# A change to a kernel

A Trainium2 kernel in raw Bass. Each change is traced through the code before it is run; then its result is given, and at the end why.

## The inputs

From the reference program:

~~~python
D_MODEL = 1024
BATCH = 1
SEQ = 256
DEPTH = 1
D_MIX = D_MODEL
LRU_WIDTH = D_MIX // 4
LRU_BLOCKS = 4
LRU_CONV = 4
LRU_C = 8.0
HG_HEADS = 4
HG_DK = 64
HG_DV = 64
HG_CHUNK = 64
ATT_HEADS = 8
ATT_HD = 64
MOBA_BLOCK = 256
MOBA_TOPK = 3
Q_BLOCK = 64
D_FF = 4 * D_MODEL
EPS = 1e-6
NEG = -1e30
TINY = 1e-30
SPLITS = (LRU_WIDTH, LRU_WIDTH,
          HG_HEADS * HG_DK, HG_HEADS * HG_DK, HG_HEADS * HG_DV, HG_HEADS * HG_DV,
          ATT_HEADS * ATT_HD, ATT_HEADS * ATT_HD, ATT_HEADS * ATT_HD)
D_IN = sum(SPLITS)
D_OUT_CAT = LRU_WIDTH + HG_HEADS * HG_DV + ATT_HEADS * ATT_HD
GLA_HEADS = 4
GLA_DK = 128
GLA_DV = 256
GLA_RANK = 16
GLA_TAU = 16.0
GLA_CHUNK = 64
GLA_QK = GLA_HEADS * GLA_DK
GLA_V = GLA_HEADS * GLA_DV
SGU_GROUPS = 8
SGU_CH = D_MODEL // SGU_GROUPS
SGU_W = SGU_GROUPS * SGU_CH
SGU_CHUNK = 128
PEER_HEADS = 8
PEER_NKEYS = 128
PEER_NEXP = PEER_NKEYS * PEER_NKEYS
PEER_DQ = 256
PEER_TOPK = 16
PEER_BLOCK = 128
IN_WIDTH = sum(IN_SIZES)
def setup_inputs(seed=0):
    out = dict(first_inputs(seed))
    for name, value in second_inputs(seed + 1).items():
        if name != "x":
            out[name + "_2"] = value
    return out
def setup_inputs(seed=0):
    import zlib
    import numpy as np
    out = dict(_drawn_inputs(seed))
    spreads = {}
    factors = {'lru_ba': 8.0,
     'lru_bx': 8.0,
     'hg_norm_w': 4.724,
     'lru_out_norm': 2.936,
     'b_ada_2': 4.011,
     'norm1_w_2': 8.0,
     'b_alpha_2': 8.0,
     'gla_norm_w_2': 8.0,
     'sgu_ln_w_2': 8.0,
     'sgu_ln_b_2': 8.0,
     'sgu_b_2': 8.0,
     'norm2_w_2': 8.0,
     'peer_w_q_2': 8.0,
     'peer_keys1_2': 8.0,
     'peer_keys2_2': 8.0,
     'peer_down_2': 8.0,
     'peer_up_2': 8.0,
     'final_norm_w_2': 2.818}
    for name, (base, spread) in spreads.items():
        noise = np.random.default_rng([zlib.crc32(name.encode()), seed]).standard_normal(out[name].shape)
        drawn = base * np.exp(spread * noise) if base else spread * noise
        out[name] = __import__('jax').numpy.asarray(drawn.astype(out[name].dtype))
    for name, factor in factors.items():
        out[name] = (out[name] * factor).astype(out[name].dtype)
    return out
~~~

## The kernel

This version passes the check below. Parts that the changes do not touch are left out, as marked.

~~~python
import concourse.bass as bass
from concourse import mybir
from concourse.alu_op_type import AluOpType as ALU
from contextlib import ExitStack
import numpy as np
F32 = mybir.dt.float32
F32R = mybir.dt.float32r
U32 = mybir.dt.uint32
BF16 = mybir.dt.bfloat16
ACT = mybir.ActivationFunctionType
AX = mybir.AxisListType
P = 128
D = 1024
T = 256
TT = T // P
KC = D // P
EPS = 1e-6
TINY = 1e-30
NEXP_ROWS = 128
R = 4
N_IN_F, N_IN_M, N_WOUT, N_FFN, N_IN2_F, N_IN2_M, N_WOUT2, N_WQ, N_PEER = 8, 8, 8, 32, 8, 48, 8, 16, NEXP_ROWS
T_IN_F = 0
T_IN_M = T_IN_F + N_IN_F
T_IN_QK = T_IN_M + N_IN_M
T_WOUT = T_IN_QK + N_IN_F
T_FFN = T_WOUT + N_WOUT
T_IN2_F = T_FFN + 2 * N_FFN
T_IN2_M = T_IN2_F + N_IN2_F
T_WOUT2 = T_IN2_M + N_IN2_M
# ... lines 30 to 36 left out
ADA_IN_FFN = 12
GROUPS = ["mix_T", "in_M", "y_T", "wout", "mlp_T", "ffn", "in2_T", "m_sv", "m_su", "m_v", "m_r",
# ... lines 39 to 42 left out
def acc_freed(group, bank):
    before = GROUPS[:GROUPS.index(group)]
    if not before or group == "peer":
        return None
    if group == "in_M":
        return (("turned_lo", turn("mix", 4, 1)), ("gy_done", 1), ("ri_done", 1), ("ld_done", 1))[bank]
    if group == "wout":
# ... lines 50 to 60 stand in the diff
def acc_filled(group, bank):
    before = GROUPS[:GROUPS.index(group)]
    return sum(4 if g in TRANSPOSES else 3 for g in before) + bank + 1
# ... lines 64 to 83 stand in the diff
def scaled_at(name, n):
    return 2 * SCALED.index(name) + n
def squared(name, n=2):
    return 2 * SQUARES.index(name) + n
def rooted(name):
    return ROOTS.index(name) + 1
# ... lines 90 to 96 left out
    def sync(self):
        self.eng.wait_ge(self.sem, self.n)
def build(nc, x, stream, ada, cols, rows, lru_w, hgmask, causal, alibi, iota, walr, wup, sguw, keys, out):
    ctx = ExitStack()
    with ctx:
        def sb(name, shape, dt=F32):
            return ctx.enter_context(nc.sbuf_tensor(name, shape, dt))
        sems = {}
        def S(name):
            if name not in sems:
                sems[name] = ctx.enter_context(nc.semaphore(name))
            return sems[name]
# ... lines 109 to 116 stand in the diff
        xs = sb("xs", [P, TT * D])
        ident = sb("ident", [P, P])
        col = sb("col", [P, NCOLS])
        st = sb("st", [P, 64])
        mod = sb("mod", [P, 32])
        arena = sb("arena", [P, 32768])
        xres = xs[:, :].rearrange("p (a d) -> p a d", a=TT)
# ... lines 124 to 131 left out
        def take(n, *dims):
            a = arena[:, top[0]:top[0] + n]
            top[0] += n
            assert top[0] <= 32768, top[0]
            if len(dims) == 2:
                a = a.rearrange("p (a b) -> p a b", a=dims[0])
            if len(dims) == 3:
                a = a.rearrange("p (a b c) -> p a b c", a=dims[0], b=dims[1])
            return a
        xn = take(2048, TT, D)
        xg = take(2048, KC, T)
        tmp = take(1024)
        ones = take(128)
        neghalf, sil, one = st[:, 48:56], st[:, 56:64], st[:, 46:47]
        gate1 = take(1024)
# ... lines 147 to 154 left out
        tiny = take(16)
# ... lines 156 to 159 left out
        att = take(1024, 8, P)
# ... lines 161 to 171 left out
        qk = take(2048, 8, T)
# ... lines 173 to 175 left out
        def ada_sum(g):
            if g in (0, 1, 8, 9):
                return gate2[:, (g % 2) * 512:(g % 2 + 1) * 512]
            if g >= 10:
                return tmp[:, (g % 2) * 512:(g % 2 + 1) * 512]
            return ada_late[:, (g - 2) * 512:(g - 1) * 512]
        hkf, hqf, h1f, h2f = (t_.rearrange("p a b -> p (a b)") for t_ in (hk, hq, h1, h2))
        AT = take(1536, 12, P)
        go = take(2048, TT, D)
# ... lines 185 to 188 left out
        wal = take(128, KC, 16)
        wupt = t1.rearrange("p a b -> p (a b)")[0:16, 0:512]
# ... lines 191 to 196 stand in the diff
        ky = take(256, 2, P)
        scs = take(4096, 32, P)
# ... lines 199 to 210 left out
        tiu = take(256, 16, 16)
        t1f = take(256, 16, 16)
# ... lines 213 to 224 stand in the diff
        def tot_copy(h):
            return h1f if h == 1 else h2f[:, TOT_AT[h]:TOT_AT[h] + 512 // h]
        def c_(name, j=None, n=1):
            a, b = COLS[name]
            return col[:, a:b] if j is None else col[:, a + j:a + j + n]
        def s_(k, n=2):
            return st[:, 2 * k:2 * k + n]
        in2_sq = st[:, 40:44]
        SS = dict(mix=0, lru=1, att=2, mlp=3, fin=4, n1=5, sgm=6, sgv=7, n2=8, last=9, sgs=10)
        RS_AT = 12
        raw_full = [S(f"raw_full{s}") for s in range(R)]
        ada_full = [S(f"ada_full{s}") for s in range(R)]
        hi_done, lo_done, tile_used = S("hi_done"), S("lo_done"), S("tile_used")
        acc_ready = S("acc_ready")
# ... lines 239 to 241 left out
        def _(sp):
            def tile(slot, row, free):
                if free is not None:
                    sp.wait_ge(lo_done, free)
                sp.dma_start(raw[:, slot, :], stream[bass.ds(row, P), :]).then_inc(raw_full[slot], 16)
# ... lines 247 to 279 left out
            first = ADA_IN_FFN + R + 26
            with sp.Fori(0, 6) as i:
                for u in range(R):
                    for n in (first + 2 * u, first + 2 * u + 1):
                        tile(n % R, i * (2 * R * P) + n * P, i * (2 * R) + (n - R + 1))
                    n = ADA_IN_FFN + R + u
                    ada_tile(n, i * (R * P) + n * P, i * R + (n - R + 1))
            for n in range(first + 48, T_IN2_F + 8):
                tile(n % R, n * P, n - R + 1)
            sp.wait_ge(S("fin_done"), 2)
            sp.wait_ge(S("ada_cols"), 8)
            sp.dma_start(wal.rearrange("p a b -> p (a b)"), walr).then_inc(S("consts2_in"), 16)
            sp.dma_start(wupt, wup).then_inc(S("consts2_in"), 16)
            sp.dma_start(rw.rearrange("p a b -> p (a b)"), rows[:, 2 * D:4 * D].to_broadcast([P, 2 * D]))\
                .then_inc(S("consts2_in"), 16)
            sp.dma_start(sgw.rearrange("p a b -> p (a b)"), sguw).then_inc(S("consts2_in"), 16)
            sp.dma_start(gla_w, rows[:, D:2 * D].to_broadcast([P, D])).then_inc(S("consts2_in"), 16)
            sp.dma_start(caus, causal).then_inc(S("consts2_in"), 16)
            with sp.Fori(0, (T_WOUT2 + 4 - T_IN2_F - 8) // R) as i:
                for u in range(R):
                    tile(u, i * (R * P) + (T_IN2_F + 8 + u) * P, i * R + (T_IN2_F + 8 - R + u + 1))
            sp.wait_ge(S("go_done"), 1)
            for n in range(ADA_FIRST, ADA_FIRST + R):
                ada_tile(n)
            for n in range(T_WOUT2 + 4, T_WOUT2 + 8):
                tile(n % R, n * P, n - R + 1)
            for n in range(ADA_FIRST + R, ADA_FIRST + R + 2):
                ada_tile(n)
            for n in range(T_WQ, T_WQ + 8):
# ... lines 309 to 311 left out
                if n == T_WQ + 2:
                    sp.wait_ge(S("ada_rows"), 2)
                    sp.dma_start(gate2, rows[:, 6 * D:7 * D].to_broadcast([P, D])).then_inc(S("gate2_b"), 16)
            sp.wait_ge(S("unturned"), scaled_at("wq", 2))
# ... lines 316 to 338 left out
        def _(pool):
# ... lines 340 to 343 left out
            def los(a, b):
                with pool.Fori(0, (b - a) // R) as i:
                    for u in range(R):
                        lo((a + u) % R, i * R + (a + u + 1))
                for n in range(b - (b - a) % R, b):
                    lo(n % R, n + 1)
            own = Steps(pool, S("pool_steps"))
            def rs(name, tt=None):
                a = 2 * (RS_AT + SS[name])
                return st[:, a:a + 2] if tt is None else st[:, a + tt:a + tt + 1]
            def root(sem, count, total, dst, scale):
                pool.wait_ge(sem, count)
                own(nc.gpsimd.tensor_scalar(dst, total, scale, EPS, ALU.mult, ALU.add))
                own.sync()
                nc.gpsimd.tensor_tensor(dst, dst, neghalf[:, 0:dst.shape[-1]], ALU.pow).then_inc(S("roots"), 1)
# ... lines 359 to 368 left out
            root(S("hg_ss"), 1, hss, hrs, 1.0 / 64)
            lo(T_WOUT % R, T_WOUT + 1)
# ... lines 371 to 382 stand in the diff
            los(T_IN2_M + 40 + R - 1, T_WQ + 1)
            root(S("squares"), squared("wq", 1), s_(SS["n2"])[:, 0:1], rs("n2", 0), 1.0 / D)
            lo((T_WQ + 1) % R, T_WQ + 2)
            root(S("squares"), squared("wq", 2), s_(SS["n2"])[:, 1:2], rs("n2", 1), 1.0 / D)
            pool.wait_ge(S("unturned"), scaled_at("wq", 2))
# ... lines 388 to 396 left out
                nc.gpsimd.tensor_tensor(dst, dst, neghalf[:, 0:1], ALU.pow).then_inc(S("roots"), 1)
        @block.scalar
        def _(act):
            def hi(slot, group, used):
                act.wait_ge(raw_full[slot], group * 16 + 16)
                if used is not None:
                    act.wait_ge(tile_used, used)
                nc.scalar.activation(whi[:, slot, :], raw[:, slot, :], ACT.Copy).then_inc(hi_done, 1)
            def his(a, b):
                with act.Fori(0, (b - a) // R) as i:
                    for u in range(R):
                        hi((a + u) % R, i + (a + u) // R, i * R + (a + u + 1 - R))
                upper_of(b - (b - a) % R, b)
            def upper_of(a, b):
                for n in range(a, b):
                    hi(n % R, n // R, n + 1 - R)
            own = Steps(act, S("act_steps"))
            def rs(name, tt):
                a = 2 * (RS_AT + SS[name]) + tt
                return st[:, a:a + 1]
            def sums(src, tt, n, scratch, dst, done):
                nc.scalar.activation(scratch[:, tt, 0:n], src, ACT.Square, accum_out=dst[:, tt:tt + 1])\
                    .then_inc(done, 1)
            def halves(b):
                return [(2 * b + j, bank[b][:, j * T:(j + 1) * T]) for j in range(2)]
            def upper(group, gains=None, first=0, banks=range(4)):
                for b in banks:
                    act.wait_ge(acc_ready, acc_filled(group, b))
                    if gains is None:
                        last = nc.scalar.activation(xh[:, 2 * b:2 * b + 2, :],
                                                    bank[first + b][:, :].rearrange("p (a t) -> p a t", a=2), ACT.Copy)
# ... lines 428 to 433 stand in the diff
                    act.wait_ge(acc_ready, acc_filled(group, 2 * pair + 1))
                    for k, src in halves(2 * pair + 1):
                        own(nc.scalar.activation(src, src, ACT.Identity, scale=gains[:, k:k + 1], bias=shifts[:, k:k + 1]))
                    act.wait_ge(S("affine"), n_affine + pair + 1)
                    own.sync()
                    for b in (2 * pair, 2 * pair + 1):
                        nc.scalar.activation(xh[:, 2 * b:2 * b + 2, :],
                                             bank[b][:, :].rearrange("p (a t) -> p a t", a=2), ACT.Copy)\
                            .then_inc(S("turned_hi"), 1)
# ... lines 443 to 566 left out
            def unit(slot, used, n):
# ... lines 568 to 572 left out
                nc.scalar.activation(w_, u_, ACT.Square).then_inc(S("ffn_act"), 1)
            def units(base, count):
# ... lines 575 to 582 left out
                with act.Fori(0, (count - 2) // 2) as j:
                    for u in range(2):
                        unit(u, j * 4 + (base + 4 + 2 * u), j * 2 + (3 + u))
                        his_of(j, 2 + u)
# ... lines 587 to 602 stand in the diff
                        act.wait_ge(acc_ready, acc_filled(group, b))
                    else:
                        act.wait_ge(tile_used, tiles_end)
                    extra = {} if sum_to is None else dict(accum_out=sum_to[:, b:b + 1])
# ... lines 607 to 615 stand in the diff
                nc.scalar.activation(xn[:, tt, :], msv[:, tt, :], ACT.Square, bias=s_(SS["sgm"])[:, tt:tt + 1],
                                     accum_out=s_(SS["sgv"])[:, tt:tt + 1]).then_inc(S("squares"), 1)
# ... lines 618 to 622 left out
            nc.scalar.activation(t1, t1, ACT.Ln, bias=1.0).then_inc(S("z_ln"), 1)
# ... lines 624 to 626 left out
            nc.scalar.activation(t3, t1, ACT.Exp, scale=-1.0 / 16).then_inc(S("g_dec"), 1)
# ... lines 628 to 658 left out
            act.wait_ge(S("roots"), rooted("wq0"))
            act.wait_ge(S("squares"), squared("wq", 1))
            nc.scalar.activation(xn[:, 0, :], xres[:, 0, :], ACT.Copy, scale=rs("n2", 0)).then_inc(S("unturned"), 1)
            act.wait_ge(S("x3_done"), 4)
            sums(xres[:, 1, :], 1, D, xn, s_(SS["n2"]), S("squares"))
            upper_of(T_WQ + 2, T_WQ + R)
            act.wait_ge(S("gain_set"), 2)
            upper_shifted("wq_T", gain[:, 8:16], mod[:, 16:24], 2)
            his(T_WQ + R, T_PEER + R)
            act.wait_ge(S("spilled"), 32)
            def expert_units(c, i):
                k = i * R if i is not None else 0
                act.wait_ge(tile_used, k + (T_PEER + c + 1))
# ... lines 672 to 707 left out
            act.wait_ge(S("weighted"), 2 + N_PEER)
# ... lines 709 to 713 left out
            for b in range(4):
                act.wait_ge(S("x4_done"), b + 1)
                at = (b // 2, slice((b % 2) * 512, (b % 2 + 1) * 512))
                nc.scalar.activation(last_sq[:, at[0], at[1]], xres[:, at[0], at[1]], ACT.Square,
# ... lines 718 to 724 stand in the diff
                        pe.wait_ge(S("turned_lo"), turn(turned, 4, k // 2 + 1))
                    h_, l_ = whi[:, slot, k * P:(k + 1) * P], wlo[:, slot, k * P:(k + 1) * P]
# ... lines 727 to 732 stand in the diff
                pe.wait_ge(lo_done, count)
                start = start or group is not None
                for b in banks:
                    tt, half = b // 2, b % 2
# ... lines 737 to 744 left out
                    if used and b == banks[-1]:
                        last.then_inc(tile_used, 1)
                    elif final:
                        last.then_inc(acc_ready, 1)
            def m_group(a, group, turned=None, before=lambda k: None, within={}):
                for k in range(KC):
# ... lines 751 to 753 left out
                    def part(**kw):
                        m_tile((a + k) % R, a + k + 1, xh[:, k, :], xl[:, k, :], group if k == 0 else None,
                               final=(k == KC - 1), **kw)
# ... lines 757 to 762 left out
            def m_group_by_halves(a, group, twice, turned=None, before_last=lambda: None):
                def tile(k, **kw):
                    m_tile((a + k) % R, a + k + 1, xh[:, k, :], xl[:, k, :], final=(k == KC - 1), **kw)
                for k in range(KC):
                    if turned and k % 2 == 0:
                        pe.wait_ge(S("turned_lo"), turn(turned, 4, k // 2 + 1))
                    if k < KC - twice:
                        tile(k, group=group if k == 0 else None)
                    else:
                        tile(k, banks=(0, 1), used=False)
                for k in range(KC - twice, KC):
# ... lines 774 to 779 stand in the diff
                        pe.wait_ge(S(f"x_in{tt}"), 16)
                    elif name == "mlp":
                        pe.wait_ge(S("x1_done"), 2 * tt + 2)
                    else:
                        pe.wait_ge(S("unturned"), scaled_at(name, tt + 1))
# ... lines 785 to 841 left out
                f_tile(n % R, n + 1, bank[4 + n % 2][:, 0:T], None if n else "mix")
# ... lines 843 to 846 left out
            m_group(T_IN_M, "in_M",
                    before=lambda k: level_scores(k - 1) if k else None, within={KC - 1: lambda: level_scores(7)})
            def ada_columns(g):
                pe.wait_ge(ada_used, 4 * (g + 1))
                for j in range(4):
                    last = nc.tensor.matmul(bank[7][:, 4 * g + j:4 * g + j + 1], ada_sum(g)[:, j * P:(j + 1) * P], one,
                                            start=True, stop=True)
# ... lines 854 to 860 stand in the diff
                pe.wait_ge(S("in_f"), N_IN_F + 4 * (h // 2 // 2) + 2 * (h // 2 % 2) + 2)
                if h and h < 6:
# ... lines 863 to 963 left out
            for g in range(2):
# ... lines 965 to 1004 stand in the diff
                                        alT, start=True, stop=True)
# ... lines 1006 to 1047 left out
                f_tile((T_WQ + n) % R, T_WQ + n + 1, bank[4 + n][:, 0:T], None if n else "wq")
# ... lines 1049 to 1099 left out
            def expert_m(c, i, **kw):
                k = i * R if i is not None else 0
                pe.wait_ge(S("u_lo"), k + (c + 1))
                m_tile(c % R, k + (T_UP + c + 1), xh[:, c % R, :], xl[:, c % R, :], **kw)
# ... lines 1104 to 1106 left out
            with pe.Fori(0, HALF // R - 1) as i:
                for u in range(R):
                    weights4(HALF + R + u, i)
                    expert_m(R + u, i)
# ... lines 1111 to 1119 stand in the diff
            tst, tsc, ttt, stt = nc.vector.tensor_tensor, nc.vector.tensor_scalar, nc.vector.tensor_tensor, \
                nc.vector.scalar_tensor_tensor
            def rs(name, tt):
                a = 2 * (RS_AT + SS[name]) + tt
                return st[:, a:a + 1]
            def turned(name, gains, first=0):
                for b in range(4):
                    v.wait_ge(S("turned_hi"), turn(name, 4, b + 1))
# ... lines 1128 to 1130 left out
                    else:
                        for j in range(2):
                            k = 2 * b + j
# ... lines 1134 to 1139 stand in the diff
                    for j in range(2):
                        k = 2 * b + j
                        src = bank[b][:, j * T:(j + 1) * T]
                        last = tsc(src, src, gains[:, k:k + 1], shifts[:, k:k + 1], ALU.mult, ALU.add)
                    last.then_inc(S("affine"), 1)
                turned(name, None)
            def ada_tile(n):
# ... lines 1147 to 1152 left out
                if g in (8, 9) and m == 3:
                    v.wait_ge(S("ada_cols"), g - 7)
                for j in range(2):
                    k = 2 * m + j
                    src = w_[:, j * 512:(j + 1) * 512]
# ... lines 1158 to 1165 left out
                        own.sync()
            def gate_row(g, gate, rows_in):
# ... lines 1168 to 1174 stand in the diff
                else:
                    v.wait_ge(tile_used, tiles_end)
            v.wait_ge(S("col_in"), 16)
            stt(tiny[:, 0:2], c_("lam"), -1.0, c_("lam"), ALU.mult, ALU.max).then_inc(S("lam_abs"), 1)
# ... lines 1179 to 1183 left out
            ttt(sil, sil, c_("c"), ALU.mult).then_inc(S("sil_done"), 1)
            v.wait_ge(S("sil_done"), 1)
            def in_f(n):
                v.wait_ge(tile_used, n + 1 if n < N_IN_F else T_IN_QK + n - N_IN_F + 1)
                k = F_ORDER[n]
                d_, src = zF[:, k, :], bank[4 + n % 2][:, 0:T]
# ... lines 1190 to 1399 left out
            def x_half(b):
                return xres[:, b // 2, (b % 2) * 512:(b % 2 + 1) * 512]
            for b in range(4):
                filled("wout", b, T_FFN)
                ttt(x_half(b), x_half(b), bank[b][:, :], ALU.add).then_inc(S("x1_done"), 1)
            turned("mlp", c_("mlp"))
            v.wait_ge(S("squares"), squared("mlp"))
# ... lines 1407 to 1409 left out
            for i in range(N_FFN):
                v.wait_ge(S("ffn_act"), i + 1)
                if i >= 2:
                    v.wait_ge(tile_used, T_FFN + 2 * i - 1)
                ttt(ul[:, i % 2, :], bank[4 + i % 2][:, T:2 * T], uh[:, i % 2, :].bitcast(F32), ALU.subtract)\
# ... lines 1415 to 1466 stand in the diff
                for b in range(4):
                    filled(group, b, tiles_end)
                    nc.vector.tensor_copy(dst[:, b // 2, (b % 2) * 512:(b % 2 + 1) * 512], bank[b][:, :])\
                        .then_inc(S(done), 1)
# ... lines 1471 to 1474 left out
            stt(t1, t2, -1.0, t2, ALU.mult, ALU.max).then_inc(S("z_abs"), 1)
# ... lines 1476 to 1478 left out
            tsc(s_(SS["sgm"]), s_(SS["sgm"]), -1.0 / D, None, ALU.mult).then_inc(S("sg_mean"), 1)
# ... lines 1480 to 1637 left out
                nc.vector.tensor_copy(picks[:, j, :], bank[6][:, j * T:(j + 1) * T]).then_inc(S("weighted"), 1)
# ... lines 1639 to 1711 left out
def columns(v_):
    return v_.reshape(-1, P).T
# ... lines 1714 to 1718 left out
def kernel(**inputs):
# ... lines 1720 to 1723 left out
    at = np.cumsum([0, 512, 512, 1024, 1024, 16, 1024, 1024, 1024, 1024])
    q2, k2, v2, r2, alr, su, sv, ga, gb = (w_in2[:, at[j]:at[j + 1]] for j in range(9))
# ... lines 1726 to 1738 left out
    hg = a["hg_norm_w"][0]
    b_ada = a["b_ada_2"][0].reshape(6, D)
    w_ada = a["w_ada_2"][0].reshape(4, 2, P, 6, 2, 512)[:, :, :, [0, 1, 3, 4, 2, 5]]
    w_ada = w_ada.transpose(3, 4, 0, 2, 1, 5).reshape(N_ADA * P, D)
    cols = np.concatenate([
# ... lines 1744 to 1750 stand in the diff
                           a["final_norm_w_2"], b_ada[2], b_ada[5]])[None]
    lru = [a[n][0].reshape(2, 2, 64, 64).transpose(1, 2, 0, 3).reshape(P, 128) for n in ("lru_wa", "lru_wx")]
# ... lines 1753 to 1782 left out
~~~

## The check

Each version is built for the chip and then run in the instruction-level simulator with its race detector on. The run must end, and the outputs must be finite and agree with the reference within bounds. A version can fail by a data race, a semaphore race, a deadlock, NaN or inf, wrong values, a read of memory that it has not written, or a refusal by the build. The simulator fills memory that was never written with NaN and refuses most reads of bytes that still belong to an earlier tile. The race detector takes semaphore waits and drains, with what follows from them, as order. Queue order serves between TensorE's matmuls and transposes, except in the row-tile case below; on another engine it does not order a compute instruction's write after an earlier compute instruction's read, whatever the distance. It also counts as data races, when nothing orders them, two engines on one PSUM bank and 32-partition quadrant, reads included; two matmuls from different row tiles of one tiling mode into one bank and quadrant; and two Pool instructions in which different Q7 cores both read or both write the same 16 partitions, the cores being counted from each operand's start partition. A wait on an engine's compute instruction covers its earlier compute instructions. Most reads of SBUF or PSUM bytes last written under another tensor's name are refused, padding included.

## Change 1, to the kernel above

~~~diff
--- before.py
+++ after.py
@@ -50,11 +50,11 @@
         return (("turned_lo", turn("y", 4, 1)), ("turned_lo", turn("y", 4, 2)), ("a_raw", 6), ("a_pT", 6))[bank]
     last = before[-1]
     if last == "in2_T":
-        return "xg_out", bank + 1
+        return "qk_out", (7, 6, 6, 8)[bank]
     if group == "merged_T":
         return "go_done", 1
     if group == "in2_T":
-        return "unturned", scaled_at("in2", bank // 2 + 1)
+        return "ffn_lo", N_FFN
     if last == "merged_T":
         return "unturned", scaled_at("merged", bank // 2 + 1)
     return ("turned_lo", turn(last[:-2], 4, bank + 1)) if last in TRANSPOSES else (READ_OUT[last], bank + 1)
@@ -64,20 +64,26 @@
 COLS = {}
 _at = 0
 for _name, _n in [("mix", 8), ("mlp", 8), ("n1", 8), ("n2", 8), ("ygain", 8), ("bada", 32), ("c", 8),
-                  ("convw", 8), ("convb", 2), ("ba", 2), ("bx", 2), ("lam", 2), ("balpha", 4), ("sgb", 8)]:
+                  ("convw", 8), ("wfin", 8), ("convb", 2), ("ba", 2), ("bx", 2), ("lam", 2), ("balpha", 4), ("sgb", 8)]:
     COLS[_name] = (_at, _at + _n)
     _at += _n
 NCOLS = _at
+ROW_BANK = {8: 3, 9: 3, 10: 6, 11: 7}
+IN2_BANK = [0, 1, 2, 0, 1, 2, 0, 3]
+SHIFTS = dict(in2=1)
 LEVELS = [1, 2, 4, 8, 16, 32, 64]
 TOT_AT = {2: 0, 4: 256, 8: 384, 16: 448, 32: 480, 64: 496}
 F_ORDER = [0, 1, 2, 3, 6, 7, 4, 5, 8, 12, 9, 13, 10, 14, 11, 15]
 Y_BANKS = [0, 1, 4, 5]
+T_BANKS = dict(in2_T=[4, 5, 6, 7], merged_T=[4, 5, 6, 7], wq_T=[4, 5, 7, 0])
+def turn_bank(group, b):
+    return T_BANKS[group][b]
 PAIRS = [(a, b) for a in range(16) for b in range(16) if (a + 1) * (b + 1) <= 16]
 NPAIR = len(PAIRS)
-TURNS = ["mix", "y", "mlp", "in2", "merged", "wq"]
-SCALED = ["in2", "merged", "wq"]
+TURNS = ["mix", "y", "mlp", "in2", "in2n", "merged", "wq"]
+SCALED = ["merged", "wq"]
 SQUARES = ["mix", "lru", "att", "mlp", "fin", "sgv", "wq"]
-ROOTS = ["mix", "hg", "lru", "att", "fin0", "in20", "fin1", "in21", "sgv", "gla", "wq0", "wq1",
+ROOTS = ["mix", "hg", "lru", "att", "in2", "fin", "sgv", "gla", "wq0", "wq1",
          "last0", "last1"]
 def turn(name, per, n):
     return per * TURNS.index(name) + n
@@ -109,8 +115,9 @@
         raw = sb("raw", [P, R, 1024])
         whi = sb("whi", [P, R, 1024], F32R)
         wlo = sb("wlo", [P, R, 1024], F32R)
-        xh = sb("xh", [P, KC, T], F32R)
-        xl = sb("xl", [P, KC, T], F32R)
+        xhs = sb("xhs", [P, KC, T + 2], F32R)
+        xls = sb("xls", [P, KC, T + 2], F32R)
+        xh, xl = xhs[:, :, 0:T], xls[:, :, 0:T]
         ua = sb("ua", [P, 2, T])
         uh = sb("uh", [P, 2, T], F32R)
         ul = sb("ul", [P, 2, T], F32R)
@@ -191,6 +198,7 @@
         alT = t1.rearrange("p a b -> p (a b)")[0:16, 512:768]
         gss, grs = take(8), take(8)
         gain = take(16)
+        gain_fin = take(8)
         top[0] = shared
         pq = take(4096, 16, T)
         top[0] = 16384
@@ -213,12 +221,14 @@
         t2f = take(256, 16, 16)
         tg = take(256, 16, 16)
         tsm, trs = take(16), take(16)
+        in2_r = go[:, 0, 0:T]
         units3 = arena[:, :].rearrange("p (n t) -> p n t", t=T)
         fin_t = arena[:, 2048:4096].rearrange("p (a d) -> p a d", a=TT)
         fin_g = arena[:, 4096:5120]
         fin_w = arena[:, 5120:6144]
         fin_o = arena[:, 6144:8192].rearrange("p (a d) -> p a d", a=TT)
         last_sq = arena[:, 8192:10240].rearrange("p (a d) -> p a d", a=TT)
+        wshifts = tiny[:, 14:16]
         bank = [ctx.enter_context(nc.psum_tensor(f"bank{i}", [P, 512], F32)) for i in range(8)]
         def tot(h):
             return bank[7][:, :] if h == 1 else bank[6][:, TOT_AT[h]:TOT_AT[h] + 512 // h]
@@ -371,12 +381,11 @@
             root(S("squares"), squared("lru"), s_(SS["lru"]), rs("lru"), 1.0 / 256)
             los(T_WOUT + 1, T_WOUT + R + 2)
             root(S("squares"), squared("att"), s_(SS["att"]), rs("att"), 1.0 / 512)
-            los(T_WOUT + R + 2, T_IN2_F + R - 1)
-            for tt in range(TT):
-                root(S("squares"), squared("fin", tt + 1), s_(SS["fin"])[:, tt:tt + 1], rs("fin", tt), 1.0 / D)
-                root(S("fin_sq"), tt + 1, rs("n1", tt), rs("n1", tt), 1.0 / D)
-            pool.wait_ge(S("unturned"), scaled_at("in2", 2))
-            los(T_IN2_F + R - 1, T_IN2_M + 8 + R - 1)
+            los(T_WOUT + R + 2, T_IN2_F + R + 1)
+            pool.wait_ge(S("both_sq"), 1)
+            nc.gpsimd.tensor_tensor(rs("n1"), rs("n1"), neghalf[:, 0:2], ALU.pow).then_inc(S("roots"), 1)
+            root(S("squares"), squared("fin"), s_(SS["fin"]), rs("fin"), 1.0 / D)
+            los(T_IN2_F + R + 1, T_IN2_M + 8 + R - 1)
             root(S("squares"), squared("sgv"), s_(SS["sgv"]), rs("sgv"), 1.0 / D)
             los(T_IN2_M + 8 + R - 1, T_IN2_M + 40 + R - 1)
             root(S("gla_ss"), 8, gss, grs, 1.0 / 256)
@@ -428,6 +437,28 @@
                     else:
                         for k, src in halves(b):
                             last = nc.scalar.activation(xh[:, k, :], src, ACT.Copy, scale=gains[:, k:k + 1])
+                    last.then_inc(S("turned_hi"), 1)
+            def shifted(n, group, shifts):
+                for b in range(4):
+                    act.wait_ge(S("rowed"), n + b + 1)
+                    for j in range(2):
+                        src = bank[turn_bank(group, b)][:, j * T:(j + 1) * T]
+                        own(nc.scalar.activation(src, src, ACT.Identity, bias=shifts[:, 2 * b + j:2 * b + j + 1]))
+            def upper_normed(group, bs):
+                own.sync()
+                for b in bs:
+                    nc.scalar.activation(xh[:, 2 * b:2 * b + 2, :],
+                                         bank[turn_bank(group, b)][:, :].rearrange("p (a t) -> p a t", a=2), ACT.Copy)\
+                        .then_inc(S("turned_hi"), 1)
+            def upper_raw(group, gains, shifts):
+                nc.scalar.activation(xhs[:, :, T:T + 2], shifts.unsqueeze(2).to_broadcast([P, KC, 2]), ACT.Copy)\
+                    .then_inc(S("shift_hi"), 1)
+                for b in range(4):
+                    act.wait_ge(acc_ready, acc_filled(group, b))
+                    for j in range(2):
+                        k = 2 * b + j
+                        last = nc.scalar.activation(xh[:, k, :], bank[turn_bank(group, b)][:, j * T:(j + 1) * T], ACT.Copy,
+                                                    scale=gains[:, k:k + 1])
                     last.then_inc(S("turned_hi"), 1)
             def upper_shifted(group, gains, shifts, n_affine):
                 for pair in range(2):
@@ -587,16 +618,17 @@
             units(T_FFN, N_FFN)
             over_xg = xg.rearrange("p a b -> p (a b)").rearrange("p (a d) -> p a d", a=TT)
             over_z = zF.rearrange("p a b -> p (a b)")
+            upper_of(T_IN2_F + R - 1, T_IN2_F + R)
+            act.wait_ge(S("gain_set"), 1)
+            upper_raw("in2_T", gain_fin, mod[:, 0:8])
             for tt in range(TT):
                 act.wait_ge(S("x2_done"), 2 * tt + 2)
                 sums(xres[:, tt, :], tt, D, over_xg, s_(SS["fin"]), S("squares"))
-                for b in (2 * tt, 2 * tt + 1):
-                    act.wait_ge(S("x2_weighted"), b + 1)
-                    nc.scalar.activation(over_z[:, b * 512:(b + 1) * 512], bank[b][:, :], ACT.Square,
-                                         accum_out=in2_sq[:, b:b + 1]).then_inc(S("in2_sq"), 1)
-            upper_of(T_IN2_F + R - 1, T_IN2_F + R)
-            act.wait_ge(S("gain_set"), 1)
-            upper_shifted("in2_T", gain[:, 0:8], mod[:, 0:8], 0)
+            upper_of(T_IN2_F + R, T_IN2_F + R + 1)
+            for b in range(4):
+                act.wait_ge(S("x2_weighted"), b + 1)
+                nc.scalar.activation(over_z[:, b * 512:(b + 1) * 512], xn[:, b // 2, (b % 2) * 512:(b % 2 + 1) * 512],
+                                     ACT.Square, accum_out=in2_sq[:, b:b + 1]).then_inc(S("in2_sq"), 1)
             def read_out(group, tiles_end, dst, func, sum_to=None):
                 for b in range(4):
                     if b < 3:
@@ -607,9 +639,14 @@
                     last = nc.scalar.activation(dst[:, b // 2, (b % 2) * 512:(b % 2 + 1) * 512], bank[b][:, :],
                                                 func, **extra)
                     last.then_inc(S(READ_OUT[group]), 1)
-            for n in range(T_IN2_F + R, T_IN2_F + R + 3):
-                hi(n % R, n // R, n + 1 - R)
-            his(T_IN2_F + R + 3, T_IN2_M + 8 + 3)
+            upper_of(T_IN2_F + R + 1, T_IN2_M + 1)
+            shifted(0, "in2_T", mod[:, 0:8])
+            upper_of(T_IN2_M + 1, T_IN2_M + R - 1)
+            act.wait_ge(S("in2_half"), 1)
+            upper_normed("in2_T", (0, 1))
+            act.wait_ge(tile_used, T_IN2_M)
+            upper_normed("in2_T", (2, 3))
+            his(T_IN2_M + R - 1, T_IN2_M + 8 + 3)
             read_out("m_sv", T_IN2_M + 8, msv, ACT.Gelu, st[:, 2 * SS["sgs"]:2 * SS["sgs"] + 4])
             act.wait_ge(S("sg_mean"), 1)
             for tt in range(TT):
@@ -718,7 +755,7 @@
                                      accum_out=in2_sq[:, b:b + 1]).then_inc(S("last_sq"), 1)
         @block.tensor
         def _(pe):
-            def f_tile(slot, count, dst, turned=None):
+            def f_tile(slot, count, dst, turned=None, xh=xh, xl=xl, half=None):
                 pe.wait_ge(lo_done, count)
                 for k in range(KC):
                     if turned and k % 2 == 0:
@@ -727,6 +764,8 @@
                     nc.tensor.matmul(dst, h_, xh[:, k, :], start=(k == 0), stop=False)
                     nc.tensor.matmul(dst, h_, xl[:, k, :], start=False, stop=False)
                     last = nc.tensor.matmul(dst, l_, xh[:, k, :], start=False, stop=(k == KC - 1))
+                    if half and k == KC // 2 - 1:
+                        last.then_inc(S(half), 1)
                 last.then_inc(tile_used, 1)
             def m_tile(slot, count, ah, al, group=None, start=False, final=False, banks=range(4),
                        used=True):
@@ -774,6 +813,24 @@
                     if k == KC - 1:
                         before_last()
                     tile(k, banks=(2, 3))
+            def turn_of(group, src, ready, tt, bs):
+                for b in bs:
+                    pe.wait_ge(S(ready), 2 * tt + b // 2 + 1)
+                    if tt == 0:
+                        name, n = acc_freed(group, b)
+                        pe.wait_ge(S(name), n)
+                    for j in range(2):
+                        k = 2 * b + j
+                        last = nc.tensor.transpose(bank[turn_bank(group, b)][:, j * T + tt * P:j * T + (tt + 1) * P],
+                                                   src[:, tt, k * P:(k + 1) * P], ident[:, :])
+                    if tt:
+                        last.then_inc(acc_ready, 1)
+            def root_row(key, dst, done):
+                for tt in range(TT):
+                    at = 2 * (RS_AT + SS[key]) + tt
+                    last = nc.tensor.transpose(dst[:, tt * P:(tt + 1) * P], st[:, at:at + 1].to_broadcast([P, P]),
+                                               ident[:, :])
+                last.then_inc(S(done), 1)
             def transposes(group, name, src, first=0, tts=range(TT)):
                 for tt in tts:
                     if name == "mix":
@@ -854,7 +911,7 @@
                 last.then_inc(S("ada_cols"), 1)
             def ada_row(g):
                 pe.wait_ge(ada_used, 4 * (g - g % 2 + 2))
-                nc.tensor.matmul(bank[6 + g % 2][:, :], one.to_broadcast([P, P]), ada_sum(g), start=True, stop=True)\
+                nc.tensor.matmul(bank[ROW_BANK[g]][:, :], one.to_broadcast([P, P]), ada_sum(g), start=True, stop=True)\
                     .then_inc(S("ada_rows"), 1)
             def a_scores(h):
                 ps = slice(64 * (h % 2), 64 * (h % 2) + 64)
@@ -965,40 +1022,61 @@
                 ada_columns(g)
             ada_columns(2)
             transposes("mlp_T", "mlp", xres)
-            def pairs(base, count, group, name, name_of_turn):
+            LATE = 12
+            def pairs(base, count, group, name, name_of_turn, late):
                 def m_of(slot, count_, u, ready, **kw):
                     pe.wait_ge(S(name + "_lo"), ready)
                     m_tile(slot, count_, uh[:, u, :], ul[:, u, :], **kw)
                 f_tile(base % R, base + 1, bank[4][:, 0:T], name_of_turn)
                 f_tile((base + 1) % R, base + 2, bank[5][:, 0:T])
                 m_of((base + 2) % R, base + 3, 0, 1, group=group)
-                with pe.Fori(0, (count - 2) // 2) as j:
-                    for u in range(2):
-                        pe.wait_ge(S(name + "_lo"), j * 2 + (1 + u))
-                        f_tile((base + 3 + 2 * u) % R, j * 4 + (base + 4 + 2 * u), bank[4 + u][:, 0:T])
-                        m_of((base + 4 + 2 * u) % R, j * 4 + (base + 5 + 2 * u), (1 + u) % 2, j * 2 + (2 + u))
+                for first, end in ((0, LATE), (LATE, (count - 2) // 2)):
+                    with pe.Fori(first, end) as j:
+                        for u in range(2):
+                            pe.wait_ge(S(name + "_lo"), j * 2 + (1 + u))
+                            f_tile((base + 3 + 2 * u) % R, j * 4 + (base + 4 + 2 * u), bank[4 + u][:, 0:T])
+                            m_of((base + 4 + 2 * u) % R, j * 4 + (base + 5 + 2 * u), (1 + u) % 2, j * 2 + (2 + u))
+                    if end == LATE:
+                        late()
                 n = base + 2 * count - 1
                 m_of(n % R, n + 1, (count - 1) % 2, count, final=True)
-            pairs(T_FFN, N_FFN, "ffn", "ffn", "mlp")
-            for g in range(3, 8):
-                ada_columns(g)
+            def late_columns():
+                for g in range(3, 8):
+                    ada_columns(g)
+            pairs(T_FFN, N_FFN, "ffn", "ffn", "mlp", late_columns)
+            pe.wait_ge(S("mod_done"), 1)
+            turn_of("in2_T", xres, "x2_done", 0, (0, 1))
+            turn_of("in2_T", xres, "x2_done", 1, (0, 1))
+            turn_of("in2_T", xres, "x2_done", 0, (2, 3))
+            turn_of("in2_T", xres, "x2_done", 1, (2, 3))
+            def qk2_tile(n, turned=None, half=None):
+                pe.wait_ge(S("x2_done" if n < 3 else "qk_out"), n + 1 if n < 3 else n - 2)
+                f_tile((T_IN2_F + n) % R, T_IN2_F + n + 1, bank[IN2_BANK[n]][:, 0:T + 2], turned, xhs, xls, half)
+            for n in range(3):
+                qk2_tile(n, None if n else "in2")
+            pe.wait_ge(S("roots"), rooted("in2"))
+            pe.wait_ge(S("x2_done"), 4)
+            root_row("n1", bank[3], "in2_row")
+            qk2_tile(3)
+            pe.wait_ge(S("in2_row_out"), 1)
             ada_row(8)
-            transposes("in2_T", "in2", xn)
-            pe.wait_ge(S("mod_done"), 1)
+            qk2_tile(4)
+            qk2_tile(5)
+            pe.wait_ge(S("gate1_done"), 1)
             ada_row(9)
-            for n in range(2):
-                f_tile((T_IN2_F + n) % R, T_IN2_F + n + 1, bank[4 + n][:, 0:T], None if n else "in2")
-            for n in range(2, N_IN2_F):
-                pe.wait_ge(S("qk_out"), n - 1)
-                f_tile((T_IN2_F + n) % R, T_IN2_F + n + 1, bank[4 + n % 2][:, 0:T])
+            qk2_tile(6)
             pe.wait_ge(S("gate1_done"), 2)
-            pe.wait_ge(S("xg_out"), 4)
-            pe.wait_ge(S("consts2_in"), 96)
-            for k in range(KC):
-                last = nc.tensor.matmul(bank[6][0:16, 0:T], wal[:, k, :], xg[:, k, :], start=(k == 0),
-                                        stop=(k == KC - 1))
-            last.then_inc(S("alr"), 1)
-            m_group(T_IN2_M, "m_sv")
+            qk2_tile(7, half="in2_half")
+            def decays(k):
+                if k != KC - 2:
+                    return
+                pe.wait_ge(S("xg_out"), 4)
+                pe.wait_ge(S("consts2_in"), 96)
+                for k in range(KC):
+                    last = nc.tensor.matmul(bank[6][0:16, 0:T], wal[:, k, :], xg[:, k, :], start=(k == 0),
+                                            stop=(k == KC - 1))
+                last.then_inc(S("alr"), 1)
+            m_group(T_IN2_M, "m_sv", "in2n", before=decays)
             pe.wait_ge(S("alr_out"), 1)
             for h in range(4):
                 last = nc.tensor.matmul(bank[6 + h // 2][:, (h % 2) * T:(h % 2 + 1) * T], wupt[:, h * P:(h + 1) * P],
@@ -1111,9 +1189,9 @@
             with pe.Fori(0, HALF // R - 1) as i:
                 for u in range(R):
                     expert_m(HALF + u, i)
-            for b in range(4):
+            for banks in ((0, 1), (2, 3)):
                 for c in range(N_PEER - R, N_PEER):
-                    expert_m(c, None, final=(c == N_PEER - 1), banks=(b,), used=b == 3)
+                    expert_m(c, None, final=(c == N_PEER - 1), banks=banks, used=banks == (2, 3))
         @block.vector
         def _(v):
             own = Steps(v, S("dve_steps"))
@@ -1134,6 +1212,39 @@
                             last = stt(xl[:, k, :], bank[b][:, j * T:(j + 1) * T], gains[:, k:k + 1],
                                        xh[:, k, :].bitcast(F32), ALU.mult, ALU.subtract)
                     last.then_inc(S("turned_lo"), 1)
+            def shift_lower(n, shifts):
+                v.wait_ge(S("shift_hi"), n)
+                ttt(xls[:, :, T:T + 2], shifts.unsqueeze(2).to_broadcast([P, KC, 2]), xhs[:, :, T:T + 2].bitcast(F32),
+                    ALU.subtract)
+            def turned_raw(name, gains, bs=range(4)):
+                for b in bs:
+                    v.wait_ge(S("turned_hi"), turn(name, 4, b + 1))
+                    for j in range(2):
+                        k = 2 * b + j
+                        last = stt(xl[:, k, :], bank[turn_bank(name + "_T", b)][:, j * T:(j + 1) * T], gains[:, k:k + 1],
+                                   xh[:, k, :].bitcast(F32), ALU.mult, ALU.subtract)
+                    last.then_inc(S("turned_lo"), 1)
+            def rowed(group, gains, row, b):
+                for j in range(2):
+                    k = 2 * b + j
+                    src = bank[turn_bank(group, b)][:, j * T:(j + 1) * T]
+                    last = stt(src, src, gains[:, k:k + 1], row, ALU.mult, ALU.mult)
+                last.then_inc(S("rowed"), 1)
+            def turned_normed(group, name):
+                for b in range(4):
+                    v.wait_ge(S("turned_hi"), turn(name, 4, b + 1))
+                    ttt(xl[:, 2 * b:2 * b + 2, :], bank[turn_bank(group, b)][:, :].rearrange("p (a t) -> p a t", a=2),
+                        xh[:, 2 * b:2 * b + 2, :].bitcast(F32), ALU.subtract).then_inc(S("turned_lo"), 1)
+            def normed(n, d_, src, row, scale, done):
+                if n >= 2:
+                    v.wait_ge(S(done), n - 1)
+                wshift = wshifts[:, n % 2:n % 2 + 1]
+                own(nc.vector.tensor_copy(wshift, src[:, T:T + 1]))
+                own(ttt(d_, src[:, 0:T], row, ALU.mult)); own.sync()
+                if scale is None:
+                    tsc(d_, d_, wshift, None, ALU.add).then_inc(S(done), 1)
+                else:
+                    tsc(d_, d_, wshift, scale, ALU.add, ALU.mult).then_inc(S(done), 1)
             def turned_shifted(group, name, gains, shifts):
                 for b in (0, 2):
                     v.wait_ge(acc_ready, acc_filled(group, b))
@@ -1168,7 +1279,7 @@
                 v.wait_ge(S("ada_rows"), g - 7)
                 v.wait_ge(S(rows_in), 16)
                 dst = gate[:, (g % 2) * 512:(g % 2 + 1) * 512]
-                return ttt(dst, bank[6 + g % 2][:, :], dst, ALU.add)
+                return ttt(dst, bank[ROW_BANK[g]][:, :], dst, ALU.add)
             def filled(group, b, tiles_end):
                 if b < 3:
                     v.wait_ge(acc_ready, acc_filled(group, b))
@@ -1415,52 +1526,54 @@
                     .then_inc(S("ffn_lo"), 1)
                 if 2 <= i < 2 + ADA_FIRST - ADA_IN_FFN:
                     ada_tile(ADA_IN_FFN + i - 2)
+                if i == N_FFN - 2:
+                    v.wait_ge(S("ada_cols"), 8)
+                    ttt(mod[:, :], bank[7][:, 0:32], c_("bada"), ALU.add).then_inc(S("mod_done"), 1)
+                    v.wait_ge(S("mod_done"), 1)
+                    own(stt(gain[:, 0:8], mod[:, 8:16], 1.0, c_("n1"), ALU.add, ALU.mult)); own.sync()
+                    ttt(gain_fin, gain[:, 0:8], c_("wfin"), ALU.mult).then_inc(S("gain_set"), 1)
+                    stt(gain[:, 8:16], mod[:, 24:32], 1.0, c_("n2"), ALU.add, ALU.mult).then_inc(S("gain_set"), 1)
+            for b in range(4):
+                filled("ffn", b, T_IN2_F)
+                stt(x_half(b), bank[b][:, :], rs("mlp", b // 2), x_half(b), ALU.mult, ALU.add).then_inc(S("x2_done"), 1)
+            def weighted(b):
+                v.wait_ge(S("x2_done"), b + 1)
+                ttt(xn[:, b // 2, (b % 2) * 512:(b % 2 + 1) * 512], x_half(b), tmp[:, (b % 2) * 512:(b % 2 + 1) * 512],
+                    ALU.mult).then_inc(S("x2_weighted"), 1)
             v.wait_ge(S("consts1_in"), 64)
-            v.wait_ge(S("ffn_lo"), N_FFN)
-            for half in range(2):
-                own(nc.vector.tensor_copy(bank[4 + half][:, :], tmp[:, half * 512:(half + 1) * 512]))
-            own.sync()
-            for tt in range(TT):
-                for b in (2 * tt, 2 * tt + 1):
-                    filled("ffn", b, T_IN2_F)
-                    stt(x_half(b), bank[b][:, :], rs("mlp", tt), x_half(b), ALU.mult, ALU.add).then_inc(S("x2_done"), 1)
-                v.wait_ge(S("x2_done"), 2 * tt + 2)
-                for b in (2 * tt, 2 * tt + 1):
-                    ttt(bank[b][:, :], x_half(b), bank[4 + b % 2][:, :], ALU.mult).then_inc(S("x2_weighted"), 1)
-            for tt in range(TT):
-                r1, r2 = rs("fin", tt), rs("n1", tt)
-                v.wait_ge(S("in2_sq"), 2 * tt + 2)
-                own(ttt(r2, in2_sq[:, 2 * tt:2 * tt + 1], in2_sq[:, 2 * tt + 1:2 * tt + 2], ALU.add)); own.sync()
-                v.wait_ge(S("roots"), rooted(f"fin{tt}"))
-                tsc(r2, r2, r1, r1, ALU.mult, ALU.mult).then_inc(S("fin_sq"), 1)
-            v.wait_ge(S("ada_cols"), 8)
-            ttt(mod[:, :], bank[7][:, 0:32], c_("bada"), ALU.add).then_inc(S("mod_done"), 1)
-            v.wait_ge(S("mod_done"), 1)
-            stt(gain[:, 0:8], mod[:, 8:16], 1.0, c_("n1"), ALU.add, ALU.mult).then_inc(S("gain_set"), 1)
-            for tt in range(TT):
-                v.wait_ge(S("roots"), rooted(f"in2{tt}"))
-                for b in (2 * tt, 2 * tt + 1):
-                    last = tsc(xn[:, tt, (b % 2) * 512:(b % 2 + 1) * 512], bank[b][:, :], rs("n1", tt), rs("fin", tt),
-                               ALU.mult, ALU.mult)
-                last.then_inc(S("unturned"), 1)
-            v.wait_ge(S("gain_set"), 1)
-            turned_shifted("in2_T", "in2", gain[:, 0:8], mod[:, 0:8])
+            shift_lower(SHIFTS["in2"], mod[:, 0:8])
+            weighted(0)
+            turned_raw("in2", gain_fin, (0, 1))
+            weighted(1)
+            turned_raw("in2", gain_fin, (2, 3))
+            weighted(2)
+            weighted(3)
+            both, ones_sq = s_(SS["sgm"]), s_(SS["sgv"])
+            v.wait_ge(S("squares"), squared("fin"))
+            own(tsc(ones_sq, s_(SS["fin"]), EPS / D, EPS * EPS, ALU.mult, ALU.add))
+            v.wait_ge(S("in2_sq"), 4)
+            parts = in2_sq.rearrange("p (a b) -> p a b", a=2)
+            own(ttt(both.unsqueeze(2), parts[:, :, 0:1], parts[:, :, 1:2], ALU.add)); own.sync()
+            r2 = st[:, 2 * (RS_AT + SS["n1"]):2 * (RS_AT + SS["n1"]) + 2]
+            stt(r2, both, 1.0 / D, ones_sq, ALU.mult, ALU.add).then_inc(S("both_sq"), 1)
+            v.wait_ge(S("in2_row"), 1)
+            nc.vector.tensor_copy(in2_r, bank[3][:, 0:T]).then_inc(S("in2_row_out"), 1)
+            v.wait_ge(S("in2_row_out"), 1)
+            for n in range(N_IN2_F):
+                v.wait_ge(tile_used, T_IN2_F + n + 1)
+                normed(n, qk[:, n, :], bank[IN2_BANK[n]], in2_r, 128 ** -0.5 if n < 4 else None, "qk_out")
+                if 2 <= n < 6:
+                    rowed("in2_T", gain_fin, in2_r, n - 2)
+                if n in (4, 6):
+                    gate_row(8 + (n - 4) // 2, gate1, "gate1_b").then_inc(S("gate1_done"), 1)
+            turned_normed("in2_T", "in2n")
+            for b in range(4):
+                nc.vector.tensor_copy(xg[:, 2 * b:2 * b + 2, :],
+                                      bank[turn_bank("in2_T", b)][:, :].rearrange("p (a t) -> p a t", a=2))\
+                    .then_inc(S("xg_out"), 1)
+            v.wait_ge(S("roots"), rooted("fin"))
             for tt in range(TT):
                 stt(xres[:, tt, :], xres[:, tt, :], rs("fin", tt), tmp, ALU.mult, ALU.mult).then_inc(S("fin_done"), 1)
-            def in2_f(n):
-                v.wait_ge(tile_used, T_IN2_F + n + 1)
-                tsc(qk[:, n, :], bank[4 + n % 2][:, 0:T], 128 ** -0.5 if n < 4 else 1.0, None, ALU.mult)\
-                    .then_inc(S("qk_out"), 1)
-            for n in range(2):
-                in2_f(n)
-            for b in range(4):
-                nc.vector.tensor_copy(xg[:, 2 * b:2 * b + 2, :], bank[b][:, :].rearrange("p (a t) -> p a t", a=2))\
-                    .then_inc(S("xg_out"), 1)
-            for g in (8, 9):
-                gate_row(g, gate1, "gate1_b").then_inc(S("gate1_done"), 1)
-            stt(gain[:, 8:16], mod[:, 24:32], 1.0, c_("n2"), ALU.add, ALU.mult).then_inc(S("gain_set"), 1)
-            for n in range(2, N_IN2_F):
-                in2_f(n)
             v.wait_ge(S("alr"), 1)
             nc.vector.tensor_copy(alT, bank[6][0:16, 0:T]).then_inc(S("alr_out"), 1)
             def read_out(group, tiles_end, dst, done):
@@ -1744,7 +1857,7 @@
         columns(a["norm_mix"][0]), columns(a["norm_mlp"][0]), columns(a["norm1_w_2"][0]), columns(a["norm2_w_2"][0]),
         columns(np.concatenate([a["lru_out_norm"][0], hg, hg, hg, hg, a["att_out_norm"][0]])),
         columns(b_ada[[0, 1, 3, 4]].reshape(-1)), columns(a["c_2"][0]),
-        a["lru_conv_w"][0].reshape(4, 2, P).transpose(2, 1, 0).reshape(P, 8), columns(a["lru_conv_b"][0]),
+        a["lru_conv_w"][0].reshape(4, 2, P).transpose(2, 1, 0).reshape(P, 8), columns(a["norm_final"]), columns(a["lru_conv_b"][0]),
         columns(a["lru_ba"][0]), columns(a["lru_bx"][0]), columns(a["lru_lambda"][0]), columns(a["b_alpha_2"][0]),
         a["sgu_b_2"][0].T], 1)
     rows = np.concatenate([a["norm_final"], a["gla_norm_w_2"][0], a["sgu_ln_w_2"][0], a["sgu_ln_b_2"][0],
~~~

### Trace

1. The hunks, in order.
- `acc_freed`: in2_T now waits `ffn_lo` 32, and m_sv waits `qk_out` (7, 6, 6, 8).
- Tables: adds the `wfin` columns, `ROW_BANK`, `IN2_BANK`, `T_BANKS`, and the turn group "in2n". SCALED loses in2, and ROOTS becomes in2, fin.
- Buffers: `xhs`/`xls` are [P, 8, 258]. `gain_fin`, `in2_r` and `wshifts` are new views.
- Pool: one pow on `both_sq`, then root fin, with `los` split at T_IN2_F+R+1.
- ACT: adds `shifted`, `upper_normed` and `upper_raw`, and reorders the `upper_of` calls around in2.
- PE: adds `half`, `turn_of` and `root_row`. `pairs` is split at LATE=12, qk2 tiles go to banks 0-3, and `decays` runs inside m_sv. The last expert tiles go by bank pairs.
- DVE: adds `turned_raw`, `rowed`, `normed` and `turned_normed`. The `mod` computation moves into the FFN loop, and `fin_done` moves to after `xg_out`.
- Host: `norm_final` columns. The SP program has no hunk.

2. Tile numbers. T_IN_M = 8, T_IN_QK = 16, T_WOUT = 24, T_FFN = 32, T_IN2_F = 32+64 = 96, T_IN2_M = 104, R = 4.

3. Does the PE's wait in `late_columns` block the FFN? The first `Fori` ends at j=11, u=1, with `m_of` at `ffn_lo` 25. `ada_columns(7)` needs `ada_used` 32. Counting from `ADA_IN_FFN` = 12, DVE adds tile 31 at i=21, before `ffn_lo` 25. SP issues that tile in its trip 3, after weight tile 42+31 = 73, which needs `lo_done` 70. The PE has used 83 tiles by then. DVE's `v.wait_ge(S("ada_cols"), 8)` sits at i=30, whose `ffn_act` 31 needs PE tiles after `late()`, so the columns come first. This closes.

4. In2 transposes. `turn_of` writes banks 4-7. `pe.wait_ge(S("mod_done"), 1)` precedes it, so DVE's read of bank 7 is over. `ffn_lo` 32 covers banks 4 and 5, because each DVE subtract waits `ffn_act`. Source readiness is `x2_done` 2*tt + b//2 + 1. For b=3, tt=1 this is 4, and xres columns 768-1023 of row block 1 belong to half 3. `acc_ready` rises once per bank, at tt=1. This closes.

5. The shift columns of `xhs` and `xls`. ACT writes `xhs[:, :, T:T + 2]` and increments `shift_hi`. DVE waits that in `shift_lower`, then writes `xls`. The first f_tile waits `turned_lo` from later DVE instructions, which covers both. The output is 258 fp32 columns, under 512, so it stays in one bank. This closes.

6. Bank reuse in the qk2 tiles. Tiles 0, 1, 2 use banks 0, 1, 2 after `x2_done` 1, 2, 3. Tile 3 uses bank 0 after `qk_out` 1, tile 4 bank 1 after 2, tile 5 bank 2 after 3, and tile 6 bank 0 after 4. Bank 3 carries the root row (`x2_done` 4), row 8 (`in2_row_out` 1), row 9 (`gate1_done` 1) and tile 7 (`gate1_done` 2). DVE gives `gate1_done` after `normed(4)` and `normed(6)`, and the PE has issued tiles 4 and 6 before those waits. Neither a collision nor a cycle appears here.

7. Operand checks. `normed` and `rowed` read one PSUM tensor, with the row in `in2_r` in SBUF, so the Trainium skill's PSUM page limit of one PSUM tensor input for VectorE is kept. `wshift` is protected by the `qk_out` n-1 wait and `own.sync()`. `rowed` overwrites banks that `turned_raw` read. DVE first waits `tile_used`, and the PE reached that only after the fourth `turned_lo`. `root_row` reads `st` after `rooted("in2")`. Where `in2_r` and `gain_fin` fall in the arena relative to live data depends on lines left out.

8. Weight tiles on ACT. After `upper_raw` come `upper_of(99, 100)`, the squares, and `upper_of(100, 101)`. Tile 100 needs `tile_used` 97, which is PE qk2 tile 0, fed by `turned_lo`. Then the four in2 squares run and feed `both_sq`, the Pool root and `root_row`. No cycle so far. Next is:
`upper_of(T_IN2_F + R + 1, T_IN2_M + 1)` = range(101, 105), so n = 101, 102, 103, 104.
hi(104) does `act.wait_ge(raw_full[0], 26 * 16 + 16)` = 432. That is the 27th load of raw slot 0 (tiles 0, 4, ..., 104).

9. Does SP load tile 104 by then? The SP code is unchanged. `range(first + 48, T_IN2_F + 8)` is range(90, 104), so its last tile is 103. Then comes `sp.wait_ge(S("fin_done"), 2)`. Only past it does the `Fori` issue `tile(u, ..., T_IN2_F + 8 + u)`, whose first tile is 104. So slot 0 stands at 26*16 = 416 until `fin_done` reaches 2.

10. Who raises `fin_done`? In the changed DVE order it comes after the eight `normed` calls, `turned_normed("in2_T", "in2n")`, the `xg` copies, and `rooted("fin")`. `turned_normed` opens with `v.wait_ge(S("turned_hi"), turn("in2n", 4, 1))` = 4*4+1 = 17. TURNS places in2n at index 4, so in2's four increments bring the count only to 16.

11. Who gives increment 17? It comes from `upper_normed("in2_T", (0, 1))` on ACT, which stands after `upper_of(101, 105)`, `shifted(...)`, `upper_of(105, 107)` and `in2_half`. ACT is one stream in program order, and its wait inside hi(104) stands in front. The cycle is therefore:
ACT hi(104) waits `raw_full[0]` 432; SP waits `fin_done` 2; DVE waits `turned_hi` 17; ACT has not reached it.
`upper_of(105, 107)` would need the same SP progress.

12. Could something else break the cycle? In the old code `fin_done` followed the unturned writes and `turned_shifted`, whose ACT side, `upper_shifted`, preceded hi(100), so SP was released in time. The changed code has no other `fin_done` producer in print, and ada loads count on `ada_full`. The PE finishes all eight qk tiles, since tile 103 is loaded, then `m_group` needs `turned_lo` of in2n and also stops. Pool stops at lo(104) for want of hi. No engine can raise any of the three semaphores.

13. Remaining places. `decays` waits `consts2_in` 96, which lies behind the same `fin_done`, and runs at k=6 of m_sv, further along the stall. The last expert pairs keep `used` on banks (2, 3), so `tile_used` still counts once per tile.

14. Weighing. The printed memory accesses up to the stall have waits that order them. The unseen arena layout could hold an earlier race, but none is shown. The cycle in steps 8-11 rests on integer constants and unchanged SP lines, and is met on every schedule. The forecast is that the version stops in the in2 section with ACT, SP and DVE waiting on each other.

Verdict before the run: it deadlocks (chance of passing: 4 in 100).

### Result

The version deadlocked.

~~~text
DeadlockException: Deadlock detected!
simulate(): machine quiescent with 18 timeline(s) still parked — deadlock:
  core 0 I-1180: parked on SemWait { wait: SyncWait { sync_type: semaphore, id: 100, ant_name: Some("raw_full0"), wait_mode: sem_ge_imm, wait_value: Some(432), wait_reg: None }, receive_overhead_ns: 4 }
  core 0 I-333: parked on SemWait { wait: SyncWait { sync_type: semaphore, id: 119, ant_name: Some("fin_done"), wait_mode: sem_ge_imm, wait_value: Some(2), wait_reg: None }, receive_overhead_ns: 0 }
  core 0 I-3568: parked on SemWait { wait: SyncWait { sync_type: semaphore, id: 129, ant_name: Some("turned_lo"), wait_mode: sem_ge_imm, wait_value: Some(17), wait_reg: None }, receive_overhead_ns: 12 }
  core 0 I-6415: parked on SemWait { wait: SyncWait { sync_type: semaphore, id: 145, ant_name: Some("turned_hi"), wait_mode: sem_ge_imm, wait_value: Some(17), wait_reg: None }, receive_overhead_ns: 7 }
[cut]
~~~

## Trying a fix

Steps 8-11 found it: `raw_full0` 432 is tile 104, behind SP's `fin_done` 2, behind DVE's `turned_hi` 17. SP must load early; consts stay guarded. Same stale ordering: wq's `affine` base 2 counts in2's two removed increments; waits 3, 4 would never be met.

~~~diff
--- before.py
+++ after.py
@@ -295,5 +295,5 @@
                     n = ADA_IN_FFN + R + u
                     ada_tile(n, i * (R * P) + n * P, i * R + (n - R + 1))
-            for n in range(first + 48, T_IN2_F + 8):
+            for n in range(first + 48, T_IN2_F + 8 + R):
                 tile(n % R, n * P, n - R + 1)
             sp.wait_ge(S("fin_done"), 2)
@@ -306,5 +306,5 @@
             sp.dma_start(gla_w, rows[:, D:2 * D].to_broadcast([P, D])).then_inc(S("consts2_in"), 16)
             sp.dma_start(caus, causal).then_inc(S("consts2_in"), 16)
-            with sp.Fori(0, (T_WOUT2 + 4 - T_IN2_F - 8) // R) as i:
+            with sp.Fori(1, (T_WOUT2 + 4 - T_IN2_F - 8) // R) as i:
                 for u in range(R):
                     tile(u, i * (R * P) + (T_IN2_F + 8 + u) * P, i * R + (T_IN2_F + 8 - R + u + 1))
@@ -701,5 +701,5 @@
             upper_of(T_WQ + 2, T_WQ + R)
             act.wait_ge(S("gain_set"), 2)
-            upper_shifted("wq_T", gain[:, 8:16], mod[:, 16:24], 2)
+            upper_shifted("wq_T", gain[:, 8:16], mod[:, 16:24], 0)
             his(T_WQ + R, T_PEER + R)
             act.wait_ge(S("spilled"), 32)
~~~

Tiles 104-107 wait only for `lo_done` 101-104, so ACT reaches `upper_normed` and DVE reaches `fin_done`. The loop then loads 108-155 once each, and the constants arrive before `decays` needs them. The wq waits become `affine` 1 and 2, which DVE supplies. The remaining risk is a hidden fault past the stall: the arena places of `in2_r` and `gain_fin`, the use of `tiny[:, 14:16]`, or counts in left-out lines. Chance of passing: 66 in 100.

The patched version passed the check.

The run confirms that the patched version ends with agreeing outputs in the simulator; it was not run on a chip. The patch cures the loop, and no overlap or part of the change is lost.

"SP must load early" is too strong: on the printed lines, moving `fin_done` ahead of `turned_normed` would open the loop too. That was not run, and the arena places of the constants it would release are in left-out lines.

"waits 3, 4 would never be met" rests on wq's left-out `turned_shifted` call. That hunk was not tested alone, so its need is unproven.

## Why change 1 failed

The rule comes from the code: each engine's stream meets its waits in order, so a load queued behind a wait cannot help to satisfy that wait.

In the kernel before the change, `upper_shifted` preceded tile 100's split, and no second turn stood before `fin_done`.

A chip would hang too, since the Trainium skill's hang page names unsatisfiable semaphore waits as a cause.

The trace in hindsight. Steps 8 to 11 decided it, and steps 9 to 11 hold. One detail of step 8 is false: `upper_of(99, 100)` stands before `upper_raw` in the changed ACT code, not after it. The loop does not depend on it. Step 12's place for Pool is not in the printed message.

Step 13 passed over the later wait in `upper_shifted("wq_T", ..., 2)`, whose base still counted in2's dropped `affine` increments. The first run stopped before that wait, and the patched version lowers the base, so no run shows it hanging.

The arena doubt in step 7 rested on left-out lines. The patched version passed the check with the same views, so the check found no fault in them.

To carry over. When a change adds a second handshake between two engines and moves a release behind it, check whether a third engine's loads wait on that release and whether the partner engine needs those loads before its half of the handshake. When a call that increments a shared counter is dropped, recount the later waits on it.
